# A change to a kernel

A Trainium2 kernel in raw Bass. Each change is traced through the code before it is run; then its result is given, and at the end why.

## The inputs

From the reference program:

~~~python
D_MODEL = 1024
BATCH = 1
SEQ = 256
DEPTH = 1
SC_WIDTH = D_MODEL
CONV_K = 3
GMLP_WIDTH = D_MODEL
GMLP_GROUPS = 8
GMLP_GROUP_DIM = GMLP_WIDTH // GMLP_GROUPS
CHUNK = 128
N_EXPERTS = 32
TOP_K = 4
D_FF = D_MODEL
SWIGLU_LIMIT = 7.0
SWIGLU_ALPHA = 1.702
MOE_BLOCK = 256
NORM_EPS = 1e-6
D_IN = 3 * SC_WIDTH + 2 * GMLP_WIDTH + 2 * D_MODEL
kernel_name = "hybrid_conv_gmlp_moe_adaln_trunk"
_drawn_inputs = setup_inputs
def setup_inputs(seed: int = 0) -> dict:
    key = jax.random.key(seed)
    ks = jax.random.split(key, 19)
    def nrm(k, shape, std):
        return jax.random.normal(k, shape, jnp.float32) * std
    return {
        "x": nrm(ks[0], (BATCH, SEQ, D_MODEL), 1.0),
        "c": nrm(ks[1], (BATCH, D_MODEL), 1.0),
        "w_ada": nrm(ks[2], (DEPTH, D_MODEL, 6 * D_MODEL), 0.5 * D_MODEL ** -0.5),
        "b_ada": nrm(ks[3], (DEPTH, 6 * D_MODEL), 0.1),
        "norm_mix_g": 1.0 + nrm(ks[4], (DEPTH, D_MODEL), 0.05),
        "w_in": nrm(ks[5], (DEPTH, D_MODEL, D_IN), D_MODEL ** -0.5),
        "conv_w": nrm(ks[6], (DEPTH, CONV_K, SC_WIDTH), CONV_K ** -0.5),
        "w_spatial": nrm(ks[7], (DEPTH, GMLP_GROUPS, CHUNK, CHUNK), CHUNK ** -0.5),
        "b_spatial": 1.0 + nrm(ks[8], (DEPTH, GMLP_GROUPS, CHUNK), 0.1),
        "ln_v_g": 1.0 + nrm(ks[9], (DEPTH, GMLP_WIDTH), 0.05),
        "w_out": nrm(ks[10], (DEPTH, D_MODEL, D_MODEL), D_MODEL ** -0.5),
        "norm_ffn_g": 1.0 + nrm(ks[11], (DEPTH, D_MODEL), 0.05),
        "router_w": nrm(ks[12], (DEPTH, D_MODEL, N_EXPERTS), D_MODEL ** -0.5),
        "router_b": nrm(ks[13], (DEPTH, N_EXPERTS), 0.01),
        "w_gate_up": nrm(ks[14], (DEPTH, N_EXPERTS, D_MODEL, 2 * D_FF), D_MODEL ** -0.5),
        "b_gate_up": nrm(ks[15], (DEPTH, N_EXPERTS, 2 * D_FF), 0.02),
        "w_down": nrm(ks[16], (DEPTH, N_EXPERTS, D_FF, D_MODEL), D_FF ** -0.5),
        "b_down": nrm(ks[17], (DEPTH, N_EXPERTS, D_MODEL), 0.02),
        "final_norm_g": 1.0 + nrm(ks[18], (D_MODEL,), 0.05),
    }
def setup_inputs(seed=0):
    import zlib
    import numpy as np
    out = dict(_drawn_inputs(seed))
    spreads = {}
    factors = {'b_spatial': 3.601, 'ln_v_g': 6.097, 'router_b': 11.754, 'b_gate_up': 8.0, 'b_down': 8.0}
    for name, (base, spread) in spreads.items():
        noise = np.random.default_rng([zlib.crc32(name.encode()), seed]).standard_normal(out[name].shape)
        drawn = base * np.exp(spread * noise) if base else spread * noise
        out[name] = __import__('jax').numpy.asarray(drawn.astype(out[name].dtype))
    for name, factor in factors.items():
        out[name] = (out[name] * factor).astype(out[name].dtype)
    return out
~~~

## The kernel

This version passes the check below. Parts that the changes do not touch are left out, as marked.

~~~python
import concourse.bass as bass
from concourse import mybir
from contextlib import ExitStack
def hybrid_trunk(nc, x_in, c_in, w_ada, b_ada, norm_mix_g, w_in, conv_w, w_spatial, b_spatial, ln_v_g,
                 w_out, norm_ffn_g, router_w, router_b, w_gate_up, b_gate_up, w_down, b_down,
                 final_norm_g, out):
    f32r = mybir.dt.float32r
    f32, i32, u32, bf16 = mybir.dt.float32, mybir.dt.int32, mybir.dt.uint32, mybir.dt.bfloat16
    ALU, ACT, AX = mybir.AluOpType, mybir.ActivationFunctionType, mybir.AxisListType
    ds = bass.ds
    P = 128
    DEPTH, D, D_IN = w_in.shape
    T = x_in.shape[1]
    E = router_w.shape[2]
    FF = w_down.shape[2]
    NG = w_spatial.shape[1]
    TOP_K = 4
    LIMIT, ALPHA, EPS = 7.0, 1.702, 1e-6
    TA = T // P
    KT = D // P
    HALF = 512
    NH = D // HALF
    CAP = 32
# ... lines 24 to 28 left out
    QW = HALF // P
    assert DEPTH == 1 and T == 2 * P and D == 2 * HALF and FF == D and NG == KT and E == 32
    SC_X, SC_B, SC_C, U_, V_, GATE_A, GATE_B = range(7)
# ... lines 32 to 45 left out
    PARTS = 2
    units[0:4 + NH] = [("ada", 0, 0), ("ada", 0, 1), ("in", V_, 0), ("ada", 0, 2), ("ada", 0, 3), ("in", V_, 1)]
    split_units = [n for n, u in enumerate(units) if u[0] != "ada"]
    V_PIECES = KT // PARTS
    pieces = [V_PIECES if units[n][1] == V_ and units[n][0] == "in" else SPLITS for n in split_units]
    pieces_before = [sum(pieces[:j]) for j in range(len(pieces) + 1)]
    ada_units = [n for n, u in enumerate(units) if u[0] == "ada"]
    unit_no = {u: n for n, u in enumerate(units)}
    NU = len(units)
    ctx = ExitStack()
    with ctx:
        def sb(name, shape, dt=f32):
            return ctx.enter_context(nc.sbuf_tensor(name, shape, dt))
        def sem(name):
            return ctx.enter_context(nc.semaphore(name))
        with ExitStack() as early:
# ... lines 62 to 64 left out
            wh, wl = [], []
# ... lines 66 to 70 left out
            hh = sb1("hh", [P, KT, T], f32r)
            hl = sb1("hl", [P, KT, T], f32r)
# ... lines 73 to 79 left out
        HV = sb("HV", [P, TA, D])
        mod = sb("mod", [P, 3, HALF])
        EW = sb("EW", [P, 3 * HALF])
        b_gu = sb("b_gu", [P, HALF])
        ident = sb("ident", [P, P])
        iota = sb("iota", [P, CAP])
        pos = sb("pos", [P, TA, E])
        wts = sb("wts", [P, TA, E])
        cols = sb("cols", [P, 7 * KT])
        stat = sb("stat", [P, 64])
# ... lines 90 to 106 left out
        shm = late[:, 7 * P + 2 * E + KT:7 * P + 2 * E + 2 * KT]
        scm = late[:, 7 * P + 2 * E + 2 * KT:7 * P + 2 * E + 3 * KT]
# ... lines 109 to 111 left out
        hf = tmp[:, D:3 * D].rearrange("p (k t) -> p k t", t=T)
# ... lines 113 to 118 left out
        part = EW[:, 2 * HALF:2 * HALF + T]
# ... lines 120 to 132 left out
        FIXED = 2
# ... lines 134 to 139 left out
        rounds = mod[0:1, 1, 0:6 * E + 1].bitcast(i32)
        pcol = stat[:, 50:51]
# ... lines 142 to 146 left out
        UNITS = 6
# ... lines 148 to 161 left out
        def down_row(u, k):
            return unit_pair(u)[:, k // KQ, (k % KQ) * D:(k % KQ + 1) * D]
# ... lines 164 to 168 left out
        S = work[:, 0:256].rearrange("p (a s) -> p a s", a=TA)
# ... lines 170 to 176 left out
        SwT = work[:, 1792:1792 + T]
        yw = EW[:, HALF + QC:HALF + 2 * QC]
        gs, sg, ua = EW[:, 0:QC], EW[:, HALF:HALF + QC], EW[:, 2 * HALF:2 * HALF + QC]
        gfin = unit_pair(UNITS * (E - 2) + 2)[:, 0, 0:D]
        B = [ctx.enter_context(nc.psum_tensor(f"B{n}", [P, HALF], f32)) for n in range(8)]
        Yb = [B[0:NH], B[NH:2 * NH]]
# ... lines 183 to 189 stand in the diff
        ada_used = sem("ada_used"); weighed_ready = sem("weighed_ready"); ada_summed = sem("ada_summed"); ones_ready = sem("ones_ready"); split_h = sem("split_h"); split_l = sem("split_l")
        c_ident = sem("c_ident"); c_iota = sem("c_iota"); c_pcol = sem("c_pcol"); c_late = sem("c_late"); pool_step = sem("pool_step")
        ws_masked = sem("ws_masked")
        dve_step = sem("dve_step")
        act_step = sem("act_step")
        x_sq = sem("x_sq"); x_var = sem("x_var"); x_std = sem("x_std"); xn_ready = sem("xn_ready")
# ... lines 196 to 202 stand in the diff
        sec_done = sem("sec_done")
        sec_act = sem("sec_act")
        sec_dve = sem("sec_dve")
        sp_done = sem("sp_done"); sp_used = sem("sp_used"); m_sum = sem("m_sum"); mh_ready = sem("mh_ready"); m_ready = sem("m_ready")
        hh_ready = sem("hh_ready"); hl_ready = sem("hl_ready")
# ... lines 208 to 214 left out
        wT_ready = sem("wT_ready"); table_ready = sem("table_ready"); order_ready = sem("order_ready"); list_ready = sem("list_ready"); c_order = sem("c_order"); x_added = sem("x_added"); y_zero = sem("y_zero"); pos_moved = sem("pos_moved"); over_ready = sem("over_ready")
# ... lines 216 to 224 left out
        y_all = sem("y_all"); x3_sq = sem("x3_sq"); x3_var = sem("x3_var"); x3_std = sem("x3_std"); o_ready = sem("o_ready"); xg_ready = sem("xg_ready"); oa_ready = sem("oa_ready"); rst_ready = sem("rst_ready")
# ... lines 226 to 233 left out
        VS, NMU, VSS, VVAR, VSTD, VRST = 10, 14, 16, 18, 20, 22
        SS2, VAR2, STD2, RST2 = 24, 30, 32, 34
        SS3, VAR3, STD3, RST3 = 36, 42, 44, 46
        WARM = 49
        EPS_AT = 48
# ... lines 239 to 252 left out
        def landed(n):
            if n in ASIDE:
                return s_aside[ASIDE.index(n)], 16
            return s_slot[place(n) % RING], 16 * (place(n) // RING + 1)
        def product_done(eng, j):
            if j == 0:
                eng.wait_ge(v_part, 1)
            elif j == 1:
                eng.wait_ge(v_done, TA * NH)
            elif j < NH + NH * NS:
# ... lines 263 to 265 left out
        def first_bank(part, g):
            return B[(4 if part == 0 else 0) + g]
# ... lines 268 to 270 left out
        def two_of(t, c):
            return t[:, 2 * c:2 * c + 2, :]
        def by_row(t):
            return t[:, :, :].rearrange("p (k s) n -> p k (s n)", s=2)
        block = ctx.enter_context(nc.Block())
        @block.sync
        def _(sp):
            sp.dma_start(x_sb[:, :, :], x_in[0].rearrange("(a p) n -> p a n", p=P)).then_inc(s_x, 16)
            for n, (kind, s, h) in enumerate(units):
                if n not in ASIDE and place(n) >= RING:
# ... lines 281 to 283 left out
                    else:
                        sp.wait_ge(split_l, pieces_before[split_units.index(m) + 1])
                if kind == "ada" and s == 0:
                    side, kind_of = h // 2, h % 2
                    c0 = D * kind_of + HALF * side
                    src = w_ada[0].rearrange("(k p) n -> p k n", p=P)[:, :, c0:c0 + HALF]
                    dst = raw_slot(n).rearrange("p (k n) -> p k n", k=KT)
                elif kind == "ada":
                    src = ada_v[h, :, :, 4 * HALF * s:4 * HALF * (s + 1)]
                    dst = raw_slot(n).rearrange("p (k n) -> p k n", k=2)
                elif kind == "in" and s == V_:
                    src = in_v[:, 4 * h:4 * h + 4, V_ * D:V_ * D + D]
                    dst = raw_slot(n).rearrange("p (k n) -> p k n", k=4)
                else:
                    c0 = (s * D if kind == "in" else 0) + h * HALF
                    src = (in_v if kind == "in" else out_v)[:, :, c0:c0 + HALF]
                    dst = raw_slot(n).rearrange("p (k n) -> p k n", k=KT)
# ... lines 301 to 306 stand in the diff
                    sp.wait_ge(modT_done, 4)
                    sp.dma_start(ws_nat, w_spatial[0].rearrange("g t s -> t g s")).then_inc(s_ws, 16)
                    sp.dma_start(lng, ln_v_g[0].partition_broadcast(P)).then_inc(s_lng, 16)
                    sp.dma_start(bs_all, b_spatial[0].partition_broadcast(P)).then_inc(s_bs, 16)
                if n == split_units[3]:
                    for j in range(4):
                        sp.dma_start(mod[32 * j:32 * j + 32, 1:3, :], ba[j][1:3].partition_broadcast(32)).then_inc(s_bada_rest, 16)
                if n == split_units[5]:
                    gf = norm_ffn_g[0].rearrange("(j n) -> j n", j=NH)
                    for j in range(NH):
                        sp.dma_start(gffn[32 * j:32 * j + 32, :], gf[j].partition_broadcast(32)).then_inc(s_gffn, 16)
# ... lines 318 to 322 left out
                    for i in range(TA * NH):
                        h_dn = i % NH
                        sp.dma_start(b_dn[E * i:E * i + E, :], b_down[0][:, h_dn * HALF:(h_dn + 1) * HALF]).then_inc(s_bdn, 16)
# ... lines 326 to 334 left out
            sp.wait_ge(split_l, pieces_before[-3])
            load(1, 0)
            sp.wait_ge(split_l, pieces_before[-2])
# ... lines 338 to 342 left out
            sp.wait_ge(split_l, pieces_before[-1])
# ... lines 344 to 369 left out
            before, e = next_expert(E - 1 - TURN, UNITS, last=True)
            u = UNITS * E - 1
            sp.wait_ge(released, before + UNITS)
            for g, s_half in enumerate((s_unit[u % SLOTS], s_last)):
                sp.dma_start(unit_pair(u)[:, g, :], dn_v[e, 1, :, g, :]).then_inc(s_half, 16)
# ... lines 375 to 384 stand in the diff
            done = [0]
            def one(ins, signal):
                ins.then_inc(pool_step, 1)
                done[0] += 1
                pool.wait_ge(pool_step, done[0])
                if signal is not None:
                    pool.nop().then_inc(signal, 1)
            G_ = nc.gpsimd
            one(G_.memset(ident[:, :], 0.0), None)
            one(G_.affine_select(out=ident[:, :], in_=ident[:, :], compare_op=ALU.not_equal, fill=1.0,
                                 base=0, pattern=[[-1, P]], channel_multiplier=1), c_ident)
            one(G_.iota(iota[:, :], pattern=[[1, CAP]], base=0, channel_multiplier=0,
                        allow_small_or_imprecise_dtypes=True), c_iota)
            one(G_.iota(pcol, pattern=[[1, 1]], base=0, channel_multiplier=1,
                        allow_small_or_imprecise_dtypes=True), c_pcol)
            one(G_.memset(stat[:, EPS_AT:EPS_AT + 1], EPS), c_eps)
            pool.wait_ge(s_ws, 16)
            one(G_.affine_select(out=ws_nat, in_=ws_nat, compare_op=ALU.is_ge, fill=0.0,
                                 base=0, pattern=[[0, NG], [-1, P]], channel_multiplier=1), ws_masked)
            one(G_.memset(below, 1.0), None)
            one(G_.affine_select(out=below, in_=below, compare_op=ALU.is_gt, fill=0.0,
                                 base=0, pattern=[[1, P]], channel_multiplier=-1), None)
            one(G_.memset(ones, 1.0), None)
            one(G_.memset(stack, 0.0), None)
            for j in range(4):
                v = stack[32 * j:32 * j + 32, :]
                one(G_.affine_select(out=v, in_=v, compare_op=ALU.not_equal, fill=1.0,
                                     base=0, pattern=[[-1, E]], channel_multiplier=1), c_late if j == 3 else None)
            pool.wait_ge(lg_done, 1)
            one(G_.memset(yw, 0.0), y_zero)
            one(G_.memset(SwT, 0.0), y_zero)
            one(G_.iota(handicap, pattern=[[-1, E]], base=0, channel_multiplier=0,
                        allow_small_or_imprecise_dtypes=True), None)
            for q in range(FIXED):
                one(G_.memset(handicap[:, q:q + 1], float(E * E * (FIXED - q))), None)
            one(G_.iota(rank_at[:, 0:FIXED], pattern=[[1, FIXED]], base=0, channel_multiplier=0,
# ... lines 421 to 429 stand in the diff
        def _(act):
            A = nc.scalar.activation
            act.dma_start(rows[4 * KT:5 * KT, :], c_in[0].rearrange("(k p) -> k p", p=P)).then_inc(s_rows, 16)
            act.dma_start(rows[0:KT, :], norm_mix_g[0].rearrange("(k p) -> k p", p=P)).then_inc(s_rows, 16)
            act.dma_start(rows[KT:4 * KT, :], conv_w[0].rearrange("j (k p) -> (j k) p", p=P)).then_inc(s_rows, 16)
            act.dma_start(rows[5 * KT:7 * KT, :], b_ada[0][0:2 * D].rearrange("(k p) -> k p", p=P)).then_inc(s_rows, 16)
            act.wait_ge(cols_ready, 1)
            A(cT, cols[:, 4 * KT:5 * KT], ACT.Silu).then_inc(silu_done, 1)
            act.wait_ge(s_x, 16)
            for a in range(TA):
                A(junk[a], x_sb[:, a, :], ACT.Square, accum_out=stat[:, SS + a:SS + a + 1]).then_inc(x_sq, 1)
            act.wait_ge(x_var, 1)
            A(stat[:, STD:STD + TA], stat[:, VAR:VAR + TA], ACT.Sqrt).then_inc(x_std, 1)
            def split_high(j, cs=None):
                n = split_units[j]
                src = raw_slot(n).rearrange("p (k n) -> p k n", k=KT)
                for c in range(pieces[j]) if cs is None else cs:
                    if j < PARTS and c < pieces[j] // 2:
                        act.wait_ge(s_first[j], 16)
                    else:
                        act.wait_ge(*landed(n))
# ... lines 451 to 469 stand in the diff
                    act.wait_ge(v_done, NH * h + a + 1)
                    A(HV[:, a, h * HALF:(h + 1) * HALF], B[4 + 2 * h + a][:, :], ACT.Gelu,
                      accum_out=stat[:, VS + 2 * a + h:VS + 2 * a + h + 1]).then_inc(v_gelu, 1)
            split_high(3)
            act.wait_ge(v_mu, 1)
            for a in range(TA):
                A(junk[a], HV[:, a, :], ACT.Square, bias=stat[:, NMU + a:NMU + a + 1],
                  accum_out=stat[:, VSS + a:VSS + a + 1]).then_inc(v_sq, 1)
            act.wait_ge(v_var, 1)
            A(stat[:, VSTD:VSTD + TA], stat[:, VVAR:VVAR + TA], ACT.Sqrt).then_inc(v_std, 1)
            def m_high(h, b):
                act.wait_ge(m_sum, 2 * h + b + 1)
                A(mh[:, 4 * h + 2 * b:4 * h + 2 * b + 2, :], accB[:, 2 * b:2 * b + 2, :], ACT.Copy).then_inc(mh_ready, 1)
            for h in range(NH):
                for n, s in enumerate(SECTIONS):
                    for b in range(2):
                        if b == 1 and NS * h + n < NS * NH - 1:
                            split_high(NH + NS * h + n + 2)
# ... lines 488 to 490 left out
                        bank = B[m % 6][:, :]
# ... lines 492 to 494 left out
                        if s == SC_C:
                            if h > 0:
                                act.wait_ge(m_sum, 2 * (h - 1) + b + 1)
                            A(accA[:, 2 * b:2 * b + 2, :], bank.rearrange("p (t n) -> p t n", n=T), ACT.Copy).then_inc(sec_act, 1)
                        elif s == U_:
                            if h > 0:
                                act.wait_ge(m_sum, 2 * (h - 1) + b + 1)
                            A(accC[:, 2 * b:2 * b + 2, :], bank.rearrange("p (t n) -> p t n", n=T), ACT.Gelu).then_inc(sec_act, 1)
                        else:
# ... lines 504 to 509 left out
                            A(sig, bank, ACT.Sigmoid).then_inc(sec_act, 1)
                m_high(h, 1)
            split_high(len(split_units) - 1)
            act.wait_ge(mod_ready, 1)
            for h in range(NH):
                for q in range(4):
                    A(gate[h][32 * q:32 * q + 32, :], mod[32 * h:32 * h + 32, 1, :], ACT.Copy).then_inc(gm_sb, 1)
            A(stat[:, WARM:WARM + 1], stat[:, VVAR:VVAR + 1], ACT.Sqrt).then_inc(act_step, 1)
            for n in range(TA * NH):
                act.wait_ge(x2_ready, n + 1)
                a, h = n % TA, n // TA
                A(gffn_all, x_sb[:, a, h * HALF:(h + 1) * HALF], ACT.Square,
                  accum_out=stat[:, SS2 + 2 * a + h:SS2 + 2 * a + h + 1]).then_inc(x2_sq, 1)
                act.wait_ge(x2_sq, n + 1)
                if n == TA - 1:
                    for a2 in range(TA):
                        act.wait_ge(h2T_done, a2 + 1)
                        A(hT[:, 0:QW, a2 * P:(a2 + 1) * P], B[a2][:, :].rearrange("p (k t) -> p k t", t=P), ACT.Copy).then_inc(h2T_act, 1)
            act.wait_ge(x2_var, 1)
            A(stat[:, STD2:STD2 + TA], stat[:, VAR2:VAR2 + TA], ACT.Sqrt).then_inc(x2_std, 1)
            act.wait_ge(h2T_done, 4)
            A(hT[:, QW:KT, P:T], B[3][:, :].rearrange("p (k t) -> p k t", t=P), ACT.Copy).then_inc(h2T_act, 1)
            act.wait_ge(part_done, 1)
            A(part, B[6][:, 0:T], ACT.Copy).then_inc(part_ready, 1)
            act.wait_ge(top_ready, 1)
            for a in range(TA):
                A(topw[:, a, :], top[:, a, 0:TOP_K], ACT.Exp, bias=negm[:, a:a + 1],
                  accum_out=esum[:, a:a + 1]).then_inc(exp_done, 1)
            act.wait_ge(gathered, 1)
            A(halves(hg), paired(Db[:, 0:QC]), ACT.Copy).then_inc(hg_ready, 1)
            act.wait_ge(wT_done, 1)
            A(wT, B[7][:, 0:T], ACT.Copy).then_inc(wT_ready, 1)
            def one_round(n):
                act.wait_ge(gmin_ready, n + 1)
                A(sg, gs, ACT.Sigmoid, scale=ALPHA).then_inc(sig_ready, 1)
                act.wait_ge(gathered, n + 2)
                A(halves(hg), paired(Db[:, 0:QC]), ACT.Copy).then_inc(hg_ready, 1)
                act.wait_ge(actT_done, n + 1)
                A(actT, Xb[:, 0:QC].rearrange("p (q s) -> p q s", q=KQ), ACT.Copy).then_inc(actT_ready, 1)
                act.wait_ge(swT_done, n + 1)
                A(SwT, Ub[:, 0:T], ACT.Copy).then_inc(swT_ready, 1)
            act.wait_ge(table_ready, 2)
            n_all = act.value_load(total, min_val=E, max_val=ALL_ROUNDS)
# ... lines 553 to 577 stand in the diff
            steps = [0]
            def step(ins):
                steps[0] += 1
                ins.then_inc(dve_step, 1)
                dve.wait_ge(dve_step, steps[0])
            dve.wait_ge(rowsT_done, 1)
            V.tensor_copy(cols[:, :], B[6][:, 0:7 * KT]).then_inc(cols_ready, 1)
            dve.wait_ge(cols_ready, 1)
            step(V.scalar_tensor_tensor(cols[:, 6 * KT:7 * KT], cols[:, 6 * KT:7 * KT], 1.0, cols[:, 0:KT], ALU.add, ALU.mult))
            dve.wait_ge(c_ident, 1)
            V.tensor_reduce(row_sum, ident[:, 0:P:32], AX.X, ALU.add).then_inc(sums_ready, 1)
# ... lines 589 to 591 left out
            V.tensor_scalar(stat[:, VAR:VAR + TA], stat[:, SS:SS + TA], 1.0 / D, EPS, ALU.mult, ALU.add).then_inc(x_var, 1)
            dve.wait_ge(x_std, 1)
            step(V.reciprocal(stat[:, RST:RST + TA], stat[:, STD:STD + TA]))
            for a in range(TA):
                V.tensor_scalar(HV[:, a, :], x_sb[:, a, :], stat[:, RST + a:RST + a + 1], None, ALU.mult).then_inc(xn_ready, 1)
            def add_bias(i):
                if i == 1:
                    dve.wait_ge(s_bada_rest, 64)
                dve.wait_ge(ada_summed, i)
                V.tensor_tensor(mod[:, i, :], B[7][:, :], mod[:, i, :], ALU.add).then_inc(mod_ready, 1)
            def split_low(j, cs=None):
                src = raw_slot(split_units[j]).rearrange("p (k n) -> p k n", k=KT)
# ... lines 604 to 609 stand in the diff
                for g in range(2):
                    dve.wait_ge(ada_used, 2 * side + g + 1)
# ... lines 612 to 637 stand in the diff
                if q == 0 and i > 1:
                    dve.wait_ge(ada_summed, i - 1)
                w = raw_slot(n).rearrange("p (k j n) -> p k j n", k=2, j=4)
                if q == 0:
                    step(V.tensor_scalar(weighed[:, :, :], w[:, 0], cT[:, 0:1], None, ALU.mult))
                else:
                    step(V.scalar_tensor_tensor(weighed[:, :, :], w[:, 0], cT[:, 2 * q:2 * q + 1], weighed[:, :, :], ALU.mult, ALU.add))
                V.scalar_tensor_tensor(weighed[:, :, :], w[:, 1], cT[:, 2 * q + 1:2 * q + 2], weighed[:, :, :], ALU.mult, ALU.add).then_inc(ada_used, 1)
# ... lines 646 to 648 left out
            split_low(2)
            weigh(1, 0)
            split_low(3)
            dve.wait_ge(v_gelu, TA * NH)
            step(V.tensor_tensor(stat[:, NMU:NMU + TA], stat[:, VS:VS + 4:2], stat[:, VS + 1:VS + 4:2], ALU.add))
            V.tensor_scalar(stat[:, NMU:NMU + TA], stat[:, NMU:NMU + TA], -1.0 / D, None, ALU.mult).then_inc(v_mu, 1)
            dve.wait_ge(v_sq, TA)
            V.tensor_scalar(stat[:, VVAR:VVAR + TA], stat[:, VSS:VSS + TA], 1.0 / D, EPS, ALU.mult, ALU.add).then_inc(v_var, 1)
            dve.wait_ge(v_std, 1)
            step(V.reciprocal(stat[:, VRST:VRST + TA], stat[:, VSTD:VSTD + TA]))
            dve.wait_ge(s_lng, 16)
            for a in range(TA):
                step(V.tensor_scalar(HV[:, a, :], HV[:, a, :], stat[:, NMU + a:NMU + a + 1],
                                     stat[:, VRST + a:VRST + a + 1], ALU.add, ALU.mult))
                V.tensor_tensor(HV[:, a, :], HV[:, a, :], lng, ALU.mult).then_inc(v_ready, 1)
            def tiles(bank):
                return bank[:, :].rearrange("p (t n) -> p t n", n=T)
            def m_low(h, b):
                dve.wait_ge(mh_ready, 2 * h + b + 1)
                t2 = slice(4 * h + 2 * b, 4 * h + 2 * b + 2)
                V.tensor_tensor(ml[:, t2, :], accB[:, 2 * b:2 * b + 2, :], mh[:, t2, :].bitcast(f32), ALU.subtract).then_inc(m_ready, 1)
            dve.wait_ge(s_bs, 16)
            for h in range(NH):
                for n, s in enumerate(SECTIONS):
                    for b in range(2):
                        if b == 1 and NS * h + n < NS * NH - 1:
                            split_low(NH + NS * h + n + 2)
# ... lines 676 to 678 left out
                        bank = tiles(B[m % 6])
# ... lines 680 to 684 left out
                        if s == SC_X:
# ... lines 686 to 689 left out
                            V.tensor_tensor(accA[:, two, :], accA[:, two, :], bank, ALU.mult).then_inc(sec_dve, 1)
# ... lines 691 to 697 left out
                        elif s == SC_B:
                            dve.wait_ge(sec_done, m + 1)
                            V.tensor_tensor(accB[:, two, :], accB[:, two, :], bank, ALU.mult).then_inc(sec_dve, 1)
# ... lines 701 to 704 left out
                        elif s == U_:
                            c = 2 * h + b
                            dve.wait_ge(sp_done, c + 1)
                            bias = bs_all[:, 4 * h + 2 * b:4 * h + 2 * b + 2, :].unsqueeze(2).broadcast_to([P, 2, TA, P])
                            V.tensor_tensor(stmp.rearrange("p (t a n) -> p t a n", t=2, a=TA),
                                            B[6][:, :].rearrange("p (t a n) -> p t a n", t=2, a=TA), bias, ALU.add).then_inc(sp_used, 1)
# ... lines 711 to 713 left out
                        elif s == GATE_B:
# ... lines 715 to 717 left out
                            V.tensor_tensor(accB[:, two, :], accB[:, two, :], accC[:, two, :], ALU.add).then_inc(m_sum, 1)
# ... lines 719 to 728 left out
            V.tensor_copy(shm.rearrange("p (j q) -> p j q", j=NH), st_[:, 2:4, :, 0]).then_inc(fhT_ready, 1)
            dve.wait_ge(s_gffn, 16 * NH)
# ... lines 731 to 739 left out
            for n in range(TA * NH):
                a, h = n % TA, n // TA
                cs = slice(h * HALF, (h + 1) * HALF)
# ... lines 743 to 756 left out
            def h_norm(h, a):
                cs = slice(h * HALF, (h + 1) * HALF)
# ... lines 759 to 800 left out
            def select_bias(e):
                V.tensor_copy(sel, ident[:, :].rearrange("p (g e) -> p g e", g=NQ)[:, :, ds(e, 1)].broadcast_to([P, NQ, CAP])).then_inc(sel_ready, 1)
# ... lines 803 to 805 left out
            for a in range(TA):
                V.tensor_reduce(wts[:, a, :], oh[:, a].rearrange("p j e -> p e j"), AX.X, ALU.add).then_inc(wts_ready, 1)
# ... lines 808 to 812 left out
            V.tensor_scalar(n_rounds[:, 0:FIXED], nover[0:1, 0:FIXED], 1.0, None, ALU.add).then_inc(table_ready, 1)
# ... lines 814 to 816 left out
            V.tensor_scalar(pos[:, :, 0:1], pos[:, :, 0:1], -float(CAP), None, ALU.add).then_inc(pos_moved, 1)
            dve.wait_ge(hTg_done, 1)
            V.tensor_copy(hTg, G[:, 0:QC].rearrange("p (q s) -> p q s", q=KQ)).then_inc(hTg_ready, 1)
            dve.wait_ge(c_order, 1)
# ... lines 821 to 825 left out
            step(V.scalar_tensor_tensor(hit_more, rank_row, key_turned[:, 0:1], nover, ALU.is_equal, ALU.mult, accum_out=more_col))
            step(V.scalar_tensor_tensor(hit_id, rank_row, key_turned[:, 0:1], iota[:, 0:E], ALU.is_equal, ALU.mult, accum_out=id_col))
# ... lines 828 to 831 left out
            step(V.tensor_tensor_scan(upto, unit_row, more_row, 0.0, ALU.add, ALU.add))
            V.tensor_scalar(freed, upto[0:1, :], float(UNITS), -float(UNITS), ALU.mult, ALU.add).then_inc(order_ready, 1)
            V.tensor_scalar(n_rounds[:, FIXED:E], more_row[0:1, FIXED:E], 1.0, None, ALU.add).then_inc(order_ready, 1)
            V.tensor_copy(total, upto[0:1, E - 1:E]).then_inc(table_ready, 1)
            dve.wait_ge(c_pcol, 1)
            step(V.tensor_scalar(passed, upto, pcol[:, 0:1], 0.0, ALU.is_le, ALU.add, accum_out=owner))
            step(V.scalar_tensor_tensor(hit_round, iota[:, 0:E], owner, id_row, ALU.is_equal, ALU.mult, accum_out=expert_col))
# ... lines 839 to 843 left out
            def one_round(n):
# ... lines 845 to 855 left out
                V.scalar_tensor_tensor(ua, ua, 1.0, gs, ALU.add, ALU.mult).then_inc(act_ready, 1)
# ... lines 857 to 862 left out
                V.tensor_scalar(pos[:, :, ds(e, 1)], pos[:, :, ds(e, 1)], -float(CAP), None, ALU.add).then_inc(pos_moved, 1)
                dve.wait_ge(down_done, n + 1)
                V.tensor_tensor(yw, Db[:, 0:QC], gfq, ALU.mult).then_inc(yw_ready, 1)
            dve.wait_ge(table_ready, 2)
            n_all = dve.value_load(total, min_val=E, max_val=ALL_ROUNDS)
# ... lines 868 to 888 stand in the diff
            def split_ready(j, k):
                per = KT // pieces[j]
                if k % per == 0:
                    pe.wait_ge(split_l, pieces_before[j] + k // per + 1)
            def product(o, k, left, right):
# ... lines 894 to 912 stand in the diff
                pe.wait_ge(sums_ready, 1)
                pe.wait_ge(part_row, 2 * part + g + 1)
                for q in range(QW):
                    t = M(first_bank(part, g)[:, q:q + 1], mod[:, g, P * q:P * q + P], row_sum, start=True, stop=True)
                t.then_inc(modT_done, 1)
            def sum_weighed(i):
                if i == 1:
                    pe.wait_ge(wsT_ready, 2)
                    pe.wait_ge(ones_ready, 1)
                if i == 2:
                    pe.wait_ge(mod_ready, 1)
                pe.wait_ge(weighed_ready, i)
# ... lines 925 to 933 stand in the diff
                for a in range(TA):
                    c = T * (k % 2) + P * a
# ... lines 936 to 966 stand in the diff
                for g in range(NG):
                    t = TR(B[6 + g // 4][:, P * (g % 4):P * (g % 4) + P], ws_nat[:, g, :], ident[:, :])
                t.then_inc(wsT_done, 1)
            def spatial(c):
                if c == 0:
# ... lines 972 to 975 left out
                for g in (2 * c, 2 * c + 1):
                    for a in range(TA):
                        o = T * (g % 2) + P * a
                        t = M(B[6][:, o:o + P], HV[:, a, g * P:(g + 1) * P], wsT[:, g, :], start=True, stop=True)
                t.then_inc(sp_done, 1)
            for h in range(NH):
                for i, s in enumerate(SECTIONS):
                    j = NH + NS * h + i
                    for b in range(2):
# ... lines 985 to 996 left out
                        for tt in range(2):
                            for k in range(KT):
                                split_ready(j, k)
                                cs = slice(P * (2 * b + tt), P * (2 * b + tt) + P)
                                t = product(B[m % 6][:, T * tt:T * tt + T], k, (wh[j % 2][:, k, cs], wl[j % 2][:, k, cs]),
                                            (hh[:, k, :], hl[:, k, :]))
# ... lines 1003 to 1009 left out
            def spread(dst, i, j, signal):
                rows_ = slice(32 * j, 32 * j + 32)
                M(dst[:, :], ident[rows_, 32 * j:32 * j + 1].broadcast_to([32, P]), mod[rows_, i, :], start=True, stop=True).then_inc(signal, 1)
# ... lines 1013 to 1025 left out
            for h in range(NH):
                j = NH + NS * NH + h
                for ks in (range(0, KT - 2), range(KT - 2, KT)):
                    for a in range(TA):
                        for k in ks:
# ... lines 1031 to 1033 left out
                            ts = slice(a * P, (a + 1) * P)
# ... lines 1035 to 1140 left out
            def bias():
# ... lines 1142 to 1217 left out
~~~

## The check

Each version is built for the chip and then run in the instruction-level simulator with its race detector on. The run must end, and the outputs must be finite and agree with the reference within bounds. A version can fail by a data race, a semaphore race, a deadlock, NaN or inf, wrong values, a read of memory that it has not written, or a refusal by the build. The simulator fills memory that was never written with NaN and refuses most reads of bytes that still belong to an earlier tile. The race detector takes semaphore waits and drains, with what follows from them, as order. Queue order serves between TensorE's matmuls and transposes, except in the row-tile case below; on another engine it does not order a compute instruction's write after an earlier compute instruction's read, whatever the distance. It also counts as data races, when nothing orders them, two engines on one PSUM bank and 32-partition quadrant, reads included; two matmuls from different row tiles of one tiling mode into one bank and quadrant; and two Pool instructions in which different Q7 cores both read or both write the same 16 partitions, the cores being counted from each operand's start partition. A wait on an engine's compute instruction covers its earlier compute instructions. Most reads of SBUF or PSUM bytes last written under another tensor's name are refused, padding included.

## Change 1, to the kernel above

~~~diff
--- before.py
+++ after.py
@@ -183,7 +183,7 @@
         GU, Ub, Db, Xb = B[4], B[5], B[6], B[7]
         G = GU[:, 0:QC]
         ranks = B[4][:, 0:3 * E]
-        s_x = sem("s_x"); s_rows = sem("s_rows"); s_bada_rest = sem("s_bada_rest"); s_first = [sem(f"s_first{c}") for c in range(PARTS)]; s_aside = [sem(f"s_aside{r}") for r in range(2)]; s_gffn = sem("s_gffn")
+        s_x = sem("s_x"); s_rows = sem("s_rows"); s_bada_rest = sem("s_bada_rest"); s_first = [sem(f"s_first{c}") for c in range(PARTS)]; s_ada_top = sem("s_ada_top"); s_aside = [sem(f"s_aside{r}") for r in range(2)]; s_gffn = sem("s_gffn")
         s_ws = sem("s_ws"); s_bs = sem("s_bs"); s_lng = sem("s_lng"); s_rw = sem("s_rw")
         s_bgu = sem("s_bgu"); s_bdn = sem("s_bdn"); s_gfin = sem("s_gfin"); s_out = sem("s_out")
         s_slot = [sem(f"s_slot{n}") for n in range(RING)]
@@ -196,7 +196,7 @@
         xnT_done = sem("xnT_done"); rowsT_done = sem("rowsT_done"); cols_ready = sem("cols_ready")
         silu_done = sem("silu_done"); cond_ready = sem("cond_ready")
         mod_ready = sem("mod_ready"); part_row = sem("part_row"); sums_ready = sem("sums_ready"); modT_done = sem("modT_done")
-        scale_ready = sem("scale_ready"); hT_act = sem("hT_act"); hT_dve = sem("hT_dve")
+        scale_ready = sem("scale_ready"); hT_dve = sem("hT_dve")
         wsT_done = sem("wsT_done"); wsT_ready = sem("wsT_ready")
         v_done = sem("v_done"); v_part = sem("v_part"); v_gelu = sem("v_gelu"); v_mu = sem("v_mu"); v_sq = sem("v_sq")
         v_var = sem("v_var"); v_std = sem("v_std"); v_ready = sem("v_ready")
@@ -301,6 +301,9 @@
                 if kind == "in" and s == V_:
                     sp.dma_start(dst[:, 0:2, :], src[:, 0:2, :]).then_inc(s_first[h], 16)
                     sp.dma_start(dst[:, 2:4, :], src[:, 2:4, :]).then_inc(landed(n)[0], 16)
+                elif n == unit_no[("ada", 0, 1)]:
+                    sp.dma_start(dst[:, 0:4, :], src[:, 0:4, :]).then_inc(s_ada_top, 16)
+                    sp.dma_start(dst[:, 4:8, :], src[:, 4:8, :]).then_inc(landed(n)[0], 16)
                 else:
                     sp.dma_start(dst, src).then_inc(landed(n)[0], 16)
                 if n == split_units[3]:
@@ -375,10 +378,10 @@
             before = freed_before(E - 2)
             sp.wait_ge(released, before + 3)
             sp.dma_start(gfin, final_norm_g[:].partition_broadcast(P)).then_inc(s_gfin, 16)
-            for h in range(NH):
-                cs = slice(h * HALF, (h + 1) * HALF)
-                sp.wait_ge(o_ready, h + 1)
-                sp.dma_start(out[0, P:2 * P, cs], HV[:, 1, cs]).then_inc(s_out, 16)
+            for n in range(TA * NH - 1):
+                a, cs = n // NH, slice(n % NH * HALF, (n % NH + 1) * HALF)
+                sp.wait_ge(o_ready, n + 1)
+                sp.dma_start(out[0, a * P:(a + 1) * P, cs], HV[:, a, cs]).then_inc(s_out, 16)
             sp.wait_ge(s_out, 16 * TA * NH)
         @block.gpsimd
         def _(pool):
@@ -421,9 +424,11 @@
                         allow_small_or_imprecise_dtypes=True), None)
             thirds = rank_at[:, FIXED:E].rearrange("p (g t) -> p t g", t=3)
             few = (E - FIXED) // 3
-            for t, (step, base) in enumerate(((1, FIXED), (-1, E - 1), (1, FIXED + few))):
-                one(G_.iota(thirds[:, t, :], pattern=[[step, few]], base=base, channel_multiplier=0,
-                            allow_small_or_imprecise_dtypes=True), c_order if t == 2 else None)
+            MILD = 2
+            for to, n, step, base in ((thirds[:, 0, 0:MILD], MILD, 1, FIXED + few - MILD), (thirds[:, 0, MILD:few], few - MILD, 1, FIXED),
+                                      (thirds[:, 1, :], few, -1, E - 1), (thirds[:, 2, :], few, 1, FIXED + few)):
+                one(G_.iota(to, pattern=[[step, n]], base=base, channel_multiplier=0,
+                            allow_small_or_imprecise_dtypes=True), c_order if base == FIXED + few else None)
             pool.nop().then_inc(yw_ready, 1)
             pool.nop().then_inc(swT_ready, 1)
         @block.scalar
@@ -451,19 +456,20 @@
                     if j >= 2 and c == 0:
                         product_done(act, j - 2)
                     A(part_of(wh[j % 2], c, j), part_of(src, c, j), ACT.Copy).then_inc(split_h, 1)
+            def tokens_high(k):
+                act.wait_ge(xnT_done, 1)
+                act.wait_ge(scale_ready, k // 4 + 1)
+                A(hh[:, k, :], B[k // 2][:, T * (k % 2):T * (k % 2) + T], ACT.Identity,
+                  scale=scm[:, k:k + 1], bias=shm[:, k:k + 1]).then_inc(hh_ready, 1)
             for side in range(PARTS):
                 k0 = side * KT // PARTS
                 split_high(side, (0,))
-                act.wait_ge(xnT_done, 1)
-                act.wait_ge(scale_ready, side + 1)
-                for k in (k0 + 2, k0 + 3):
-                    A(hf[:, k, :], B[k // 2][:, T * (k % 2):T * (k % 2) + T], ACT.Identity,
-                      scale=scm[:, k:k + 1], bias=shm[:, k:k + 1]).then_inc(hT_act, 1)
-                act.wait_ge(hT_dve, 2 * side + 2)
-                A(two_of(hh, 2 * side), two_of(hf, 2 * side), ACT.Copy).then_inc(hh_ready, 1)
-                act.wait_ge(hT_act, 2 * side + 2)
-                A(two_of(hh, 2 * side + 1), two_of(hf, 2 * side + 1), ACT.Copy).then_inc(hh_ready, 1)
-                split_high(side, range(1, V_PIECES))
+                tokens_high(k0)
+                tokens_high(k0 + 1)
+                split_high(side, (1,))
+                tokens_high(k0 + 2)
+                tokens_high(k0 + 3)
+                split_high(side, (2, 3))
             split_high(2)
             for h in range(NH):
                 for a in range(TA):
@@ -553,25 +559,28 @@
             with nc.Fori(0, n_all, engines=[act.engine], hint_back_edge=True) as n:
                 one_round(n)
             A(stat[:, WARM:WARM + 1], stat[:, VVAR:VVAR + 1], ACT.Sqrt).then_inc(act_step, 1)
-            act.wait_ge(y_all, TA * NH)
-            squares = [EW[:, HALF * n:HALF * n + HALF] for n in range(3)] + [HV[:, 1, 0:HALF]]
-            for n in range(TA * NH):
-                a, h = n // NH, n % NH
-                A(squares[n], Yb[a][h][:, :], ACT.Square,
-                  accum_out=stat[:, SS3 + 2 * a + h:SS3 + 2 * a + h + 1]).then_inc(x3_sq, 1)
+            squares = [EW[:, 0:HALF], mod[:, 2, :], EW[:, 2 * HALF:3 * HALF], HV[:, 0, HALF:2 * HALF]]
+            def square(n):
+                act.wait_ge(y_all, n + 1)
+                if n == TA * NH - 1:
+                    act.wait_ge(xg_ready, 1)
+                A(squares[n], Yb[n // NH][n % NH][:, :], ACT.Square,
+                  accum_out=stat[:, SS3 + n:SS3 + n + 1]).then_inc(x3_sq, 1)
+            def deviation(a):
+                act.wait_ge(x3_var, a + 1)
+                A(stat[:, STD3 + a:STD3 + a + 1], stat[:, VAR3 + a:VAR3 + a + 1], ACT.Sqrt, scale=1.0 / D,
+                  bias=stat[:, EPS_AT:EPS_AT + 1]).then_inc(x3_std, 1)
             act.wait_ge(c_eps, 1)
-            act.wait_ge(x3_var, 1)
-            A(stat[:, STD3:STD3 + TA], stat[:, VAR3:VAR3 + TA], ACT.Sqrt, scale=1.0 / D,
-              bias=stat[:, EPS_AT:EPS_AT + 1]).then_inc(x3_std, 1)
-            act.wait_ge(rst_ready, 1)
-            for h in range(NH):
-                cs = slice(h * HALF, (h + 1) * HALF)
-                act.wait_ge(xg_ready, h + 1)
-                A(HV[:, 0, cs], HV[:, 0, cs], ACT.Copy, scale=stat[:, RST3:RST3 + 1]).then_inc(oa_ready, 1)
-            for h in range(NH):
-                cs = slice(h * HALF, (h + 1) * HALF)
-                act.wait_ge(oa_ready, h + 1)
-                act.dma_start(out[0, 0:P, cs], HV[:, 0, cs]).then_inc(s_out, 16)
+            for n in range(3):
+                square(n)
+            deviation(0)
+            square(3)
+            deviation(1)
+            act.wait_ge(rst_ready, 2)
+            cs = slice(HALF, 2 * HALF)
+            A(HV[:, 1, cs], HV[:, 1, cs], ACT.Copy, scale=stat[:, RST3 + 1:RST3 + 2]).then_inc(oa_ready, 1)
+            act.wait_ge(oa_ready, 1)
+            act.dma_start(out[0, P:2 * P, cs], HV[:, 1, cs]).then_inc(s_out, 16)
         @block.vector
         def _(dve):
             V = nc.vector
@@ -604,6 +613,14 @@
                 for c in range(pieces[j]) if cs is None else cs:
                     dve.wait_ge(split_h, pieces_before[j] + c + 1)
                     V.tensor_tensor(part_of(wl[j % 2], c, j), part_of(src, c, j), part_of(wh[j % 2], c, j).bitcast(f32), ALU.subtract).then_inc(split_l, 1)
+            def tokens(k):
+                dve.wait_ge(xnT_done, 1)
+                dve.wait_ge(hh_ready, k + 1)
+                V.tensor_scalar(hf[:, k, :], B[k // 2][:, T * (k % 2):T * (k % 2) + T],
+                                scm[:, k:k + 1], shm[:, k:k + 1], ALU.mult, ALU.add).then_inc(hT_dve, 1)
+            def tokens_low(p):
+                dve.wait_ge(hT_dve, 2 * p + 2)
+                V.tensor_tensor(two_of(hl, p), two_of(hf, p), two_of(hh, p).bitcast(f32), ALU.subtract).then_inc(hl_ready, 1)
             for side in range(PARTS):
                 k0 = side * KT // PARTS
                 ks = slice(k0, k0 + KT // PARTS)
@@ -612,26 +629,22 @@
                     if side > 0:
                         dve.wait_ge(modT_done, g + 1)
                     V.tensor_copy(mod[:, g, :], first_bank(side, g)[:, :]).then_inc(part_row, 1)
-                    if side + g == 0:
-                        dve.wait_ge(modT_done, 1)
-                        step(V.tensor_tensor(shm[:, ks], first_bank(0, 0)[:, 0:QW], cols[:, 5 * KT:5 * KT + QW], ALU.add))
                 if side == PARTS - 1:
                     V.memset(cond[:, 0, :], 1.0).then_inc(ones_ready, 1)
                 dve.wait_ge(modT_done, 2 * side + 2)
-                if side > 0:
-                    step(V.tensor_tensor(shm[:, ks], first_bank(side, 0)[:, 0:QW], cols[:, 5 * KT + k0:5 * KT + k0 + QW], ALU.add))
+                step(V.tensor_tensor(shm[:, ks], first_bank(side, 0)[:, 0:QW], cols[:, 5 * KT + k0:5 * KT + k0 + QW], ALU.add))
                 step(V.tensor_tensor(scm[:, ks], first_bank(side, 1)[:, 0:QW], cols[:, ks], ALU.mult))
                 V.tensor_tensor(scm[:, ks], scm[:, ks], cols[:, 6 * KT + k0:6 * KT + k0 + QW], ALU.add).then_inc(scale_ready, 1)
                 dve.wait_ge(scale_ready, side + 1)
-                dve.wait_ge(xnT_done, 1)
-                for k in (k0, k0 + 1):
-                    V.tensor_scalar(hf[:, k, :], B[k // 2][:, T * (k % 2):T * (k % 2) + T],
-                                    scm[:, k:k + 1], shm[:, k:k + 1], ALU.mult, ALU.add).then_inc(hT_dve, 1)
-                for c in range(2):
-                    split_low(side, (c,))
-                    dve.wait_ge(hh_ready, 2 * side + c + 1)
-                    V.tensor_tensor(two_of(hl, 2 * side + c), two_of(hf, 2 * side + c), two_of(hh, 2 * side + c).bitcast(f32), ALU.subtract).then_inc(hl_ready, 1)
-                split_low(side, range(2, V_PIECES))
+                split_low(side, (0,))
+                tokens(k0)
+                tokens(k0 + 1)
+                split_low(side, (1,))
+                tokens_low(2 * side)
+                tokens(k0 + 2)
+                tokens(k0 + 3)
+                split_low(side, (2, 3))
+                tokens_low(2 * side + 1)
             def weigh(i, q):
                 n = unit_no[("ada", i, q)]
                 dve.wait_ge(*landed(n))
@@ -868,21 +881,30 @@
             with nc.Fori(0, n_all, engines=[dve.engine], hint_back_edge=True) as n:
                 one_round(n)
             dve.wait_ge(s_gfin, 16)
-            for h in range(NH):
-                dve.wait_ge(x3_sq, h + 1)
-                V.tensor_tensor(HV[:, 0, h * HALF:(h + 1) * HALF], Yb[0][h][:, :], gfin[:, h * HALF:(h + 1) * HALF], ALU.mult).then_inc(xg_ready, 1)
-            dve.wait_ge(x3_sq, TA * NH)
-            V.tensor_tensor(stat[:, VAR3:VAR3 + TA], stat[:, SS3:SS3 + 4:2], stat[:, SS3 + 1:SS3 + 4:2], ALU.add).then_inc(x3_var, 1)
-            dve.wait_ge(x3_std, 1)
-            V.reciprocal(stat[:, RST3:RST3 + TA], stat[:, STD3:STD3 + TA]).then_inc(rst_ready, 1)
-            dve.wait_ge(rst_ready, 1)
-            for h in range(NH):
-                cs = slice(h * HALF, (h + 1) * HALF)
-                V.scalar_tensor_tensor(HV[:, 1, cs], Yb[1][h][:, :], stat[:, RST3 + 1:RST3 + 2], gfin[:, cs], ALU.mult, ALU.mult).then_inc(o_ready, 1)
+            halves_of = [slice(h * HALF, (h + 1) * HALF) for h in range(NH)]
+            dve.wait_ge(y_all, TA * NH)
+            V.tensor_tensor(HV[:, 1, halves_of[1]], Yb[1][1][:, :], gfin[:, halves_of[1]], ALU.mult).then_inc(xg_ready, 1)
+            def variance(a):
+                dve.wait_ge(x3_sq, NH * (a + 1))
+                V.tensor_tensor(stat[:, VAR3 + a:VAR3 + a + 1], stat[:, SS3 + 2 * a:SS3 + 2 * a + 1], stat[:, SS3 + 2 * a + 1:SS3 + 2 * a + 2], ALU.add).then_inc(x3_var, 1)
+            def inverse(a):
+                dve.wait_ge(x3_std, a + 1)
+                V.reciprocal(stat[:, RST3 + a:RST3 + a + 1], stat[:, STD3 + a:STD3 + a + 1]).then_inc(rst_ready, 1)
+                dve.wait_ge(rst_ready, a + 1)
+            def output(a, h):
+                cs = halves_of[h]
+                V.scalar_tensor_tensor(HV[:, a, cs], Yb[a][h][:, :], stat[:, RST3 + a:RST3 + a + 1], gfin[:, cs], ALU.mult, ALU.mult).then_inc(o_ready, 1)
+            variance(0)
+            inverse(0)
+            output(0, 0)
+            variance(1)
+            output(0, 1)
+            inverse(1)
+            output(1, 0)
         @block.tensor
         def _(pe):
             M = nc.tensor.matmul
-            WARM_LOAD, WARM_SPLIT, WARM_RANK = 24, 24, 16
+            WARM_FIRST, WARM_SPLIT, WARM_RANK = 40, 8, 16
             TR = nc.tensor.transpose
             def arrived(n):
                 pe.wait_ge(*landed(n))
@@ -894,19 +916,28 @@
                 for n, (i, j) in enumerate(((0, 0), (0, 1), (1, 0))):
                     t = M(o, left[i], right[j], start=(k == 0 and n == 0), stop=(k == KT - 1 and n == 2))
                 return t
+            def keep_warm(n, bank):
+                for _ in range(n):
+                    TR(bank[:, 0:P], ident[:, :], ident[:, :])
             pe.wait_ge(c_ident, 1)
+            keep_warm(WARM_FIRST, B[5])
             pe.wait_ge(s_rows, 64)
             TR(B[6][:, 0:7 * KT], rows, ident[0:7 * KT, 0:7 * KT]).then_inc(rowsT_done, 1)
             def modulation(part, g):
                 if part + g == 0:
                     pe.wait_ge(cond_ready, 1)
                 if part > 0:
-                    pe.wait_ge(hT_act if g else hT_dve, 2)
+                    pe.wait_ge(hT_dve, 2 * g + 2)
                 n = unit_no[("ada", 0, 2 * part + g)]
-                arrived(n)
+                if part == 0 and g == 1:
+                    pe.wait_ge(s_ada_top, 16)
+                else:
+                    arrived(n)
                 w = raw_slot(n).rearrange("p (k n) -> p k n", k=KT)
                 for k in range(KT):
                     j = k % 4
+                    if part == 0 and g == 1 and k == 4:
+                        arrived(n)
                     t = M(first_bank(part, g)[32 * j:32 * j + 32, :], cond[:, k, :], w[:, k, :], start=(k < 4), stop=(k >= 4))
                 t.then_inc(ada_used, 1)
             def turn_sums(part, g):
@@ -925,9 +956,6 @@
                 for j in range(4):
                     t = M(B[7][32 * j:32 * j + 32, :], cond[:, 0, :], weighed[:, j, :], start=True, stop=True)
                 t.then_inc(ada_summed, 1)
-            def keep_warm(n, bank):
-                for _ in range(n):
-                    TR(bank[:, 0:P], ident[:, :], ident[:, :])
             modulation(0, 0)
             pe.wait_ge(xn_ready, TA)
             for k in range(KT):
@@ -936,31 +964,51 @@
                     t = TR(B[k // 2][:, c:c + P], HV[:, a, k * P:(k + 1) * P], ident[:, :])
             t.then_inc(xnT_done, 1)
             turn_sums(0, 0)
-            keep_warm(WARM_LOAD, B[6])
             modulation(0, 1)
             turn_sums(0, 1)
             keep_warm(WARM_SPLIT, B[6])
-            v_weights = [[by_row(t) for t in (wh[c], wl[c])] for c in range(PARTS)]
-            for k in range(KT):
-                c, kk = k // (KT // PARTS), k % (KT // PARTS)
-                if k == 2:
-                    modulation(1, 0)
-                    modulation(1, 1)
-                if k % 2 == 0:
-                    pe.wait_ge(hl_ready, k // 2 + 1)
-                pe.wait_ge(split_l, pieces_before[c] + kk + 1)
-                for h in range(NH):
-                    if k == 2 and h == 1:
-                        turn_sums(1, 0)
-                        turn_sums(1, 1)
+            def v_bank(h, a):
+                return B[4 + 2 * h + a][:, :]
+            def v_high(k):
+                c, kk = k // 4, k % 4
+                pe.wait_ge(hh_ready, k + 1)
+                pe.wait_ge(split_h, pieces_before[c] + kk + 1)
+                for n, w in enumerate((wh[c], wl[c])):
+                    if n == 1:
+                        pe.wait_ge(split_l, pieces_before[c] + kk + 1)
+                    for h in range(NH):
+                        for a in range(TA):
+                            M(v_bank(h, a), hh[:, k, a * P:(a + 1) * P], by_row(w)[:, kk, h * HALF:(h + 1) * HALF],
+                              start=(k == 0 and n == 0), stop=False)
+            def v_low(p, hs=range(NH)):
+                pe.wait_ge(hl_ready, p + 1)
+                for h in hs:
                     for a in range(TA):
-                        ts, ns = slice(a * P, (a + 1) * P), slice(h * HALF, (h + 1) * HALF)
-                        t = product(B[4 + 2 * h + a][:, :], k, (hh[:, k, ts], hl[:, k, ts]),
-                                    [w[:, kk, ns] for w in v_weights[c]])
+                        for k in (2 * p, 2 * p + 1):
+                            c, kk = k // 4, k % 4
+                            t = M(v_bank(h, a), hl[:, k, a * P:(a + 1) * P], by_row(wh[c])[:, kk, h * HALF:(h + 1) * HALF],
+                                  start=False, stop=(k == KT - 1))
                         if k == KT - 1:
                             t.then_inc(v_done, 1)
                         elif k == KT // PARTS - 1 and h + a == NH + TA - 2:
                             t.then_inc(v_part, 1)
+            v_high(0)
+            v_high(1)
+            v_low(0)
+            modulation(1, 0)
+            v_high(2)
+            turn_sums(1, 0)
+            v_high(3)
+            modulation(1, 1)
+            v_low(1, (0,))
+            turn_sums(1, 1)
+            v_low(1, (1,))
+            v_high(4)
+            v_high(5)
+            v_low(2)
+            v_high(6)
+            v_high(7)
+            v_low(3)
             def turn_spatial():
                 pe.wait_ge(ws_masked, 1)
                 pe.wait_ge(v_gelu, TA * NH)
~~~

### Trace

1. The hunks, in order.
- Semaphores: `s_ada_top` added, `hT_act` removed.
- Sync: unit ("ada",0,1) loads in two DMAs (`s_ada_top`, slot semaphore); three output DMAs wait on `o_ready` 1..3.
- Pool: the three `thirds` iotas of `rank_at` become four, `c_order` on the last.
- ScalarE start: `tokens_high(k)` writes `hh[:, k]` from `B[k // 2]`; `hh_ready` counts to 8.
- ScalarE end: new `squares`, per-tile `deviation`, one output DMA of `HV[:, 1, 512:1024]`.
- VectorE start: `tokens`, `tokens_low`; the `shm` add moves behind `modT_done >= 2 * side + 2`.
- VectorE end: `xg_ready` once, `variance`, `inverse`, `output`.
- TensorE: `keep_warm(40, B[5])` first; new waits in `modulation`; V product split into `v_high`, `v_low` on `B[4..7]`, interleaved with `modulation(1, g)` and `turn_sums(1, g)` on `B[0]`, `B[1]`.

2. Split load. `w[:, 0:4]` is read after `s_ada_top >= 16`, `w[:, 4:8]` after `arrived(n)` at k = 4. The slot semaphore still receives 16 for this unit, so `landed` keeps its counts.

3. Pool. few = 10, MILD = 2. First third: 10, 11, then 2..9; second: 31..22; third: 12..21. Together 2..31 once each. The bases are 10, 2, 31, 12, so `c_order` fires once, at base 12.

4. `B[k // 2]` is now read by ScalarE and VectorE for every k: two engines on one bank? ScalarE reads k = 0, 1 (`B[0]`), then 2, 3 (`B[1]`). `tokens(k)` waits `hh_ready >= k + 1`. `tokens(0)` reads `B[0][:, 0:256]` after `hh_ready >= 1` only, and `tokens_high(1)` reads `B[0][:, 256:512]`. Does anything else hold them apart? Before `tokens(0)` VectorE runs `split_low(0, (0,))`, waiting `split_h >= 1`; ScalarE issues that copy before `tokens_high(0)`, so it does not cover `tokens_high(1)`. In the other direction `tokens_high(1)` waits `xnT_done >= 1` and `scale_ready >= 1`, both raised before `tokens(0)`. It has no wait on `hT_dve`. So the ScalarE read of `B[0]` for k = 1 and the VectorE read of `B[0]` for k = 0 are unordered, on all 128 partitions. The Trainium skill's page "PSUM — Partial Sum Buffer" states that a ScalarE read with a VectorE read on one bank and quadrant collides even at disjoint columns, and the check counts such a pair as a data race, reads included.

5. The same pair on later trips. `tokens(2)` waits `hh_ready >= 3` and follows `split_low(0, (1,))` (`split_h >= 2`, issued before `tokens_high(2)`); `tokens_high(3)` on `B[1]` is uncovered. Side 1: `tokens(4)` waits 5 against `tokens_high(5)` on `B[2]`; `tokens(6)` waits 7 against `tokens_high(7)` on `B[3]`. Four unordered pairs. The removed code gave VectorE bank `k0 // 2` and ScalarE bank `k0 // 2 + 1`.

6. Is step 4 reached without an earlier stop? TensorE: `c_ident`, warm transposes into `B[5]`, rows transpose, `modulation(0, 0)` into `B[4]`, `xn_ready`, transposes, `turn_sums(0, 0)`, `modulation(0, 1)` into `B[5]`, in queue order after the warm transposes, with `start=(k < 4)` per quadrant. VectorE copies `B[5]` after `ada_used >= 2`. `turn_sums(0, 1)` raises `modT_done` to 2, VectorE forms `shm`, `scm`, raises `scale_ready` to 1, and ScalarE starts `tokens_high(0)`. No wait in that chain depends on a later instruction. `keep_warm(8, B[6])` follows `modT_done` work that waited `part_row`, which covers the earlier `cols` copy from `B[6]`.

7. Operands. `tokens_high` writes `hh` (float32r) from PSUM with pointer scale and bias; `tokens` has one PSUM tensor input and two fp32 pointer scalars, which is legal. Whether an Identity activation may write float32r, the Trainium skill does not say. `hf` for k is written by `tokens(k)` and read by `tokens_low(p)` after `hT_dve >= 2p + 2`, which also covers `hh` through `hh_ready >= 2p + 2`.

8. `v_high(0)` writes `B[4..7]` with start. VectorE last reads `B[4]`, `B[5]` before `scale_ready` 1; `hh_ready >= 1` follows from it. Ordered. Accumulation: one `start` per bank at k = 0, n = 0, each bank written whole; products hh·wh, hh·wl, hl·wh for all eight k. `v_done` order is (h, a) = (0,0), (0,1), (1,0), (1,1), matching `B[4 + 2h + a]`. `v_part` fires in `v_low(1, (1,))` at k = 3, a = 1, after all reads of `wh[0]`, `wl[0]`.

9. `modulation(1, 0)` overwrites `B[0]` after `hT_dve >= 2`, which covers `tokens(1)` and through it `hh_ready >= 2`. `modulation(1, 1)` overwrites `B[1]` after `hT_dve >= 4`, likewise.

10. A cycle in the interleave? `turn_sums(1, 0)` waits `part_row >= 3`, which VectorE gives only after side 0 ends with `tokens_low(1)`; that needs `split_h >= 4` and `hh_ready >= 4`, all from ScalarE side 0, which waits on DMA and `scale_ready` 1. `v_low(1)` needs `hl_ready >= 2`, from side 0. `turn_sums(1, 1)` needs `ada_used >= 4`, raised by `modulation(1, 1)` before it. `v_high(4)` needs `scale_ready` 2, which follows `modT_done` 4. The chain advances.

11. The tail. `square(n)` waits `y_all >= n + 1`. VectorE reads `Yb[1][1]` first, `square(3)` waits `xg_ready`. `output(0, h)` follows `x3_sq >= 2`. `variance(1)` waits `x3_sq >= 4`; `square(3)` comes after `deviation(0)`, which needs only `variance(0)`. `output(0, 1)` overwrites `HV[:, 0, 512:1024]` after `variance(1)`'s wait covers `square(3)`. `output(1, 0)` reads `B[2]` after `x3_sq >= 4`. `s_out` totals 3 × 16 + 16 = 64. The order of the `y_all` increments and the last readers of `mod[:, 2, :]` and `EW[:, 256:512]` are in lines left out.

12. Weighing. The printed waits show no deadlock, no uneven count and no unwritten read. The one fault found is in step 4: `tokens(0)` and `tokens_high(1)` touch `B[0]` from two engines with no wait in either direction, on every schedule, and step 5 repeats it on three more banks. It lies early in the run, ahead of the tail's open points. The forecast is a data race as a PSUM bank conflict on `B[0]`.

Verdict before the run: it fails with a data race (chance of passing: 4 in 100).

### Result

The version failed with a data race.

~~~text
PsumBankConflict: PSUM bank conflict (core 0): DVE READ(B0) and the earlier Activation READ(B0) both use PSUM bank 0, partitions 0-31, and nothing orders them: the earlier instruction is Activation instruction #11 and engine DVE is only synchronized with Activation instructions through #10.
Prior Instruction I-565 : ACT Activation wait:S[scale_ready]>=1 out=[dt.float32r@hh_set+256:[[2048, 128], [1, 256]]] in=[dt.float32@B0_set+256:[[512, 128], [1, 256]], dt.float32@tmp_set+7113:[[8192, 128], [1, 1]], dt.float32@tmp_set+7121:[[8192, 128], [1, 1]], 0] func=ActivationFunctionType.Identity  update:S[hh_ready]++1
Current Instruction I-853 : DVE TensorScalarPtr wait:S[hh_ready]>=1 out=[dt.float32@tmp_set+1024:[[8192, 128], [1, 256]]] in=[dt.float32@B0_set:[[512, 128], [1, 256]], dt.float32@tmp_set+7120:[[8192, 128], [1, 1]], dt.float32@tmp_set+7112:[[8192, 128], [1, 1]]] op0=AluOpType.mult reverse0=False op1=AluOpType.add reverse1=False apply_transpose=False is_tensor_scalar_addr=False is_scalar_tensor_tensor=False is_tensor_tensor_scan=False negate_second_output=False  update:S[hT_dve]++1
~~~

## Trying a fix

Step 4 found this: I-853 is `tokens(0)`, waiting `hh_ready` 1, and I-565 is `tokens_high(1)`, Activation #11, both on B0. VectorE is covered only through #10. Each `tokens` pair must wait for both ScalarE reads of its bank, which also cures step 5's banks.

~~~diff
--- before.py
+++ after.py
@@ -616,5 +616,5 @@
             def tokens(k):
                 dve.wait_ge(xnT_done, 1)
-                dve.wait_ge(hh_ready, k + 1)
+                dve.wait_ge(hh_ready, 2 * (k // 2) + 2)
                 V.tensor_scalar(hf[:, k, :], B[k // 2][:, T * (k % 2):T * (k % 2) + T],
                                 scm[:, k:k + 1], shm[:, k:k + 1], ALU.mult, ALU.add).then_inc(hT_dve, 1)
~~~

The thresholds become 2, 2, 4, 4, 6, 6, 8, 8, so VectorE enters each of `B[0]` to `B[3]` after both ScalarE reads. Neither `tokens_high` of a pair waits for the `tokens` it now precedes, and `hh_ready` still totals 8, so no deadlock or uneven count follows. The remaining risk is a second fault in the tail, where `mod[:, 2, :]` newly receives squares and its last readers are left out; that makes passing likely but not certain. Chance of passing: 83 in 100.

The patched version passed the check.

The pass confirms that waiting for both ScalarE reads of a bank removes the race; the patched version was not run on a chip. It is a cure: only the waits for even k rise, and what goes is the overlap of each pair's first `tokens` with the second `tokens_high`. The forecast's doubt about `mod[:, 2, :]` guessed at left-out lines, and the run met no fault there. No further place needs mending.

## Why change 1 failed

The deciding rule is in the check's text and agrees with the Trainium skill's page "PSUM — Partial Sum Buffer": two engines need an order on one bank and 32-partition quadrant, even when both only read, at disjoint columns.

Before the change VectorE took `(k0, k0 + 1)` and ScalarE `(k0 + 2, k0 + 3)`, which lie in different banks.

A chip would be harmed where the two reads overlap in time: that page reports `PSUM_COLLISION`, status 1004 and wrong read data (not run).

The trace in hindsight. Step 4 decided it and holds: it tested both directions of the pair. Step 5's three further pairs (waits 3, 5, 7) were not reported, since the message names one pair only; the patched version raises them to 4, 6, 8. Step 6 rested partly on left-out lines, such as the increment of `cond_ready`; the run reaching I-853 settles that. Step 7's doubt about an Identity activation writing float32r is settled for the build and the simulator by the passing run, which keeps that activation. Step 11 left the `y_all` order and the last readers of `mod[:, 2, :]` and `EW[:, 256:512]` to unseen lines, though `EW[:, 0:512]` took squares before the change too, then after `y_all >= 4` and now after `y_all >= 1`. The patched version keeps the tail, which clears it in the simulator, not on a chip.

To carry over. When a change puts two engines on slices of the same PSUM bank, check each pair of their accesses that share a 32-partition quadrant, reads included: waits must order one after the other, in either direction. A wait that covers only the slice with the matching index can leave the bank's other slice unordered.
